# A change to a kernel

A Trainium2 kernel in Tile. Each change is traced through the code before it is run; then its result is given, and at the end why.

## The inputs

From the reference program:

~~~python
D_MODEL = 1024
BATCH = 1
SEQ = 1024
DEPTH = 1
DEC_BATCH = 8
DEC_SEQ = 8
PAST_LEN = 4096
PAGE_SIZE = 128
ATT_HEADS = 16
ATT_KV_HEADS = 4
ATT_GROUP = ATT_HEADS // ATT_KV_HEADS
HEAD_DIM = 64
ATT_WIDTH = ATT_HEADS * HEAD_DIM
KV_WIDTH = ATT_KV_HEADS * HEAD_DIM
WINDOW = 128
CACHE_WIN = min(WINDOW, PAST_LEN)
ROT_DIM = HEAD_DIM // 4
ROPE_THETA = 500000.0
SSM_HEADS = 16
SSM_HEAD_DIM = 64
SSM_WIDTH = SSM_HEADS * SSM_HEAD_DIM
SSM_GROUPS = 2
SSM_HPG = SSM_HEADS // SSM_GROUPS
SSM_GROUP_W = SSM_WIDTH // SSM_GROUPS
D_STATE = 128
CONV_W = 4
SSM_CHUNK = 128
CONV_DIM = SSM_WIDTH + 2 * SSM_GROUPS * D_STATE
MIX_WIDTH = ATT_WIDTH + SSM_WIDTH
IN_PROJ = ATT_WIDTH + 2 * KV_WIDTH + SSM_WIDTH + CONV_DIM + SSM_HEADS
SPLIT_IDX = [ATT_WIDTH, ATT_WIDTH + KV_WIDTH, ATT_WIDTH + 2 * KV_WIDTH,
             ATT_WIDTH + 2 * KV_WIDTH + SSM_WIDTH,
             ATT_WIDTH + 2 * KV_WIDTH + SSM_WIDTH + CONV_DIM]
FF_RAW = -(-8 * D_MODEL // 3)
EPS = 1e-6
def setup_inputs(seed: int = 0) -> dict:
    key = jax.random.key(seed)
    ks = jax.random.split(key, 24)
    def nrm(k, shape, scale):
        return jax.random.normal(k, shape, F32) * scale
    dt0 = jnp.exp(jax.random.uniform(ks[10], (DEPTH, SSM_HEADS), F32, math.log(1e-3), math.log(1e-1)))
    return {
        "x_prompt": nrm(ks[0], (BATCH, SEQ, D_MODEL), 1.0),
        "x_sample": nrm(ks[1], (DEC_BATCH, DEC_SEQ, D_MODEL), 1.0),
        "cache_k_win": nrm(ks[2], (DEPTH, DEC_BATCH, CACHE_WIN, ATT_KV_HEADS, HEAD_DIM), 1.0),
        "cache_v_win": nrm(ks[3], (DEPTH, DEC_BATCH, CACHE_WIN, ATT_KV_HEADS, HEAD_DIM), 1.0),
        "state_conv": nrm(ks[4], (DEPTH, DEC_BATCH, CONV_W - 1, CONV_DIM), 1.0),
        "state_ssm": nrm(ks[5], (DEPTH, DEC_BATCH, SSM_HEADS, SSM_HEAD_DIM, D_STATE), 0.1),
        "g_pre_mix": 1.0 + nrm(ks[6], (DEPTH, D_MODEL), 0.02),
        "w_in": nrm(ks[7], (DEPTH, D_MODEL, IN_PROJ), D_MODEL ** -0.5),
        "attn_sinks": nrm(ks[8], (DEPTH, ATT_HEADS), 1.0),
        "conv_w": nrm(ks[9], (DEPTH, CONV_W, CONV_DIM), CONV_W ** -0.5),
        "conv_b": nrm(ks[11], (DEPTH, CONV_DIM), 0.02),
        "dt_bias": dt0 + jnp.log(-jnp.expm1(-dt0)),
        "a_log": jnp.log(jax.random.uniform(ks[12], (DEPTH, SSM_HEADS), F32, 1.0, 16.0)),
        "d_skip": 1.0 + nrm(ks[13], (DEPTH, SSM_HEADS), 0.02),
        "g_ssm_out": 1.0 + nrm(ks[14], (DEPTH, SSM_WIDTH), 0.02),
        "w_out": nrm(ks[15], (DEPTH, MIX_WIDTH, D_MODEL), MIX_WIDTH ** -0.5),
        "g_post_mix": 1.0 + nrm(ks[16], (DEPTH, D_MODEL), 0.02),
        "g_pre_ffn": 1.0 + nrm(ks[17], (DEPTH, D_MODEL), 0.02),
        "w_gate": nrm(ks[18], (DEPTH, D_MODEL, D_FF), D_MODEL ** -0.5),
        "w_up": nrm(ks[19], (DEPTH, D_MODEL, D_FF), D_MODEL ** -0.5),
        "w_down": nrm(ks[20], (DEPTH, D_FF, D_MODEL), D_FF ** -0.5),
        "g_post_ffn": 1.0 + nrm(ks[21], (DEPTH, D_MODEL), 0.02),
    }
def setup_inputs(seed=0):
    import zlib
    import numpy as np
    out = dict(_drawn_inputs(seed))
    spreads = {}
    factors = {'attn_sinks': 23.313,
     'd_skip': 18.017,
     'g_ssm_out': 3.543,
     'g_post_mix': 3.479,
     'g_pre_ffn': 3.425,
     'g_post_ffn': 16.319}
    for name, (base, spread) in spreads.items():
        noise = np.random.default_rng([zlib.crc32(name.encode()), seed]).standard_normal(out[name].shape)
        drawn = base * np.exp(spread * noise) if base else spread * noise
        out[name] = __import__('jax').numpy.asarray(drawn.astype(out[name].dtype))
    for name, factor in factors.items():
        out[name] = (out[name] * factor).astype(out[name].dtype)
    return out
~~~

## The kernel

This version passes the check below. Parts that the changes do not touch are left out, as marked.

~~~python
import math
from contextlib import ExitStack
import numpy as np
import concourse.bass as bass
import concourse.tile as tile
from concourse import mybir
F32 = mybir.dt.float32
F32R = mybir.dt.float32r
AF = mybir.ActivationFunctionType
ALU = mybir.AluOpType
PSUM = bass.MemoryType.PSUM
DRAM = bass.MemoryType.DRAM
P = 128
DM = 1024
SEQ = 1024
NB = 8
NT = 8
NS = NB * NT
TOK = SEQ + NS
HD = 64
NFF = 22
EPS = 1e-6
CH = [(0, 384), (384, 384), (768, 320)]
FFG = [2, 3, 3, 3, 3, 3, 3, 2]
C_ID, C_MASK, C_CB, C_CBS, C_BLK, C_W = 0, 128, 512, 640, 704, 712
V_GPRE, V_CW, V_CB, V_DSK, V_GSSM, V_GPM, V_GPF, V_GPO, V_SINK, V_SINKS, V_W = (
    0, 8, 56, 68, 76, 84, 92, 100, 108, 124, 125)
def hybrid_layer(ctx, tc, A):
    nc = tc.nc
    v, s, g, t = nc.vector, nc.scalar, nc.gpsimd, nc.tensor
    dma = nc.sync.dma_start
    def pool(name, bufs=1, space=None):
# ... lines 33 to 38 stand in the diff
    sp = ctx.enter_context(pool("small"))
    dr = ctx.enter_context(pool("dram", space=DRAM))
    pp = ctx.enter_context(pool("psum", space=PSUM))
    def ps(tag, name):
        return pp.tile([P, 512], F32, tag=tag, name=name, bufs={"mm": 3, "s": 2, "t": 2, "o": 1}[tag])
    cst = cp.tile([P, C_W], F32, name="cst")
    vec = cp.tile([P, V_W], F32, name="vec")
    ones = cp.tile([P, P], F32, name="ones")
    g.memset(ones, 1.0)
    ident = cst[:, C_ID:C_ID + P]
    def xtile(c, name, dt=F32R):
        return xp.tile([P, 8, CH[c][1]], dt, tag="x", bufs=6, name=name)
    def stage(n, name):
        return sp.tile([P, n], F32, tag="st", bufs=4, name=name)
    def fr(x):
        return x.bitcast(F32)
    def on(e, f):
        (s.copy if e is s else e.tensor_copy)(*f)
    def load_w(src, K, M, name, wq=None):
        with tc.high_priority():
            raw = wp.tile([P, K, M], F32, tag="raw", bufs=4, name=name + "r")
            dma(raw, src)
            hi = (wq or wp).tile([P, K, M], F32R, tag="hi", bufs=3 if wq else 5, name=name + "h")
            lo = (wq or wp).tile([P, K, M], F32R, tag="lo", bufs=3 if wq else 5, name=name + "l")
            s.copy(hi, raw)
            g.tensor_sub(lo, raw, fr(hi))
        return hi, lo
# ... lines 66 to 81 stand in the diff
        r0 = sp.tile([P, n], F32, tag="rs_r", bufs=1, name=name + "r")
        s.activation(r0, mv, AF.Ln)
        s.activation(r0, r0, AF.Exp, scale=-0.5)
        v.tensor_mul(mv, mv, r0)
        v.scalar_tensor_tensor(mv, mv, -0.5, r0, ALU.mult, ALU.mult)
        R = sp.tile([P, n], F32, tag="rs_R", bufs=2, name=name + "R")
        v.scalar_tensor_tensor(R, mv, 1.5, r0, ALU.add, ALU.mult)
        return R
    q_scr = [dr.tile([P, 4, TOK], F32, name="q_scr%d" % p) for p in range(2)]
    k_scr = [dr.tile([P, TOK], F32, name="k_scr%d" % p) for p in range(2)]
    v_scr = [dr.tile([P, TOK], F32, name="v_scr%d" % p) for p in range(2)]
    z_scr = dr.tile([P, 8, TOK], F32, name="z_scr")
    x_scr = dr.tile([P, 8, TOK], F32, name="x_scr")
    y_scr = dr.tile([P, 8, TOK], F32, name="y_scr")
    x2_scr = dr.tile([P, 8, TOK], F32, name="x2_scr")
    ac_scr = dr.tile([16, TOK], F32, name="ac_scr")
    xh, xl = [], []
    with pool("norm") as tp:
        for c, (c0, n) in enumerate(CH):
# ... lines 101 to 109 left out
            ss = ps("o", "ss%d" % c)
# ... lines 111 to 116 left out
            R = rsqrt(ss[:, :n], n, 1.0 / DM, "rs%d" % c)
            h_, l_ = xtile(c, "xh%d" % c), xtile(c, "xl%d" % c)
            for k in range(8):
                e = v if k % 2 else g
                e.tensor_mul(xin[:, k, :], xin[:, k, :], R)
                gk = vec[:, V_GPRE + k:V_GPRE + k + 1]
                s.mul(h_[:, k, :], xin[:, k, :], gk)
                v.scalar_tensor_tensor(l_[:, k, :], xin[:, k, :], gk, fr(h_[:, k, :]), ALU.mult, ALU.subtract)
            xh.append(h_)
            xl.append(l_)
    def xs_of(c):
        return [(xh[c][:, k, :], xl[c][:, k, :]) for k in range(8)]
    def in_proj(i, evac, M=P):
# ... lines 130 to 136 stand in the diff
    bcp = mixp.enter_context(pool("bc"))
    BC = [bcp.tile([P, TOK], F32, name="bc%d" % i) for i in range(4)]
    ADT = bcp.tile([P, 9, 80], F32, name="ADT")
    with pool("dtp") as vp:
        u = vp.tile([16, TOK], F32, name="dt_u")
        e_ = vp.tile([16, TOK], F32, name="dt_e")
        w_ = vp.tile([16, TOK], F32, name="dt_w")
        AD = vp.tile([80, TOK], F32, name="AD")
        dtc = vp.tile([16, 2], F32, name="dtc")
        smk = vp.tile([16, TOK], F32, name="smk16")
# ... lines 147 to 153 stand in the diff
        v.tensor_scalar(w_, e_, 1.0, None, ALU.add)
        v.scalar_tensor_tensor(e_, w_, -1.0, e_, ALU.add, ALU.subtract)
        s.activation(w_, w_, AF.Ln)
        v.tensor_sub(w_, w_, e_)
        v.scalar_tensor_tensor(u, u, 0.0, w_, ALU.max, ALU.add)
        v.tensor_copy(AD[32:48], u)
        v.tensor_scalar(w_, u, dtc[:, 1:2], -1.0, ALU.mult, ALU.mult)
        v.tensor_tensor_scan(AD[0:16], smk, w_, 0.0, ALU.mult, ALU.add)
        dma(ac_scr, AD[0:16])
# ... lines 163 to 168 left out
        for c in range(9):
            nt = P if c < 8 else NS
            tp_ = ps("t", "adT")
            t.transpose(tp_[:nt, :80], AD[:, c * P:c * P + nt], cst[:80, C_ID:C_ID + 80])
            s.copy(ADT[:nt, c, :], tp_[:nt, :80])
    with pool("conv") as cvp:
# ... lines 175 to 179 left out
        def conv_tile(wi, ti, dst):
            buf = cvp.tile([P, SB + 88], F32, tag="cbuf", bufs=2, name="cbuf")
            g.memset(buf[:, 0:3], 0.0)
            sb = buf[:, SB:].rearrange("p (b t) -> p b t", b=NB)
            g.tensor_copy(sb[:, :, 0:3], cvs[:, ti])
            def ev(c, c0, n, o):
                m = min(n, SEQ - c0)
# ... lines 187 to 193 stand in the diff
            cw = V_CW + 4 * ti
            v.tensor_scalar(acc[:, :L], buf[:, 0:L], vec[:, cw:cw + 1], vec[:, V_CB + ti:V_CB + ti + 1], ALU.mult, ALU.add)
            for k in range(1, 4):
                v.scalar_tensor_tensor(acc[:, :L], buf[:, k:k + L], vec[:, cw + k:cw + k + 1], acc[:, :L], ALU.mult, ALU.add)
            s.activation(dst[:, :SEQ], acc[:, :SEQ], AF.Silu)
            s.activation(dst[:, SEQ:].rearrange("p (b t) -> p b t", b=NB),
                         acc[:, SB:].rearrange("p (b t) -> p b t", b=NB)[:, :, 0:8], AF.Silu)
        for i in range(4):
            conv_tile(12 + i, 8 + i, BC[i])
        for i in range(8):
            xo = cvp.tile([P, TOK], F32, tag="xo", bufs=2, name="xo")
            conv_tile(16 + i, i, xo)
            dma(x_scr[:, i, :], xo)
        dma(A["o_conv"], ncv)
    with pool("ssd") as sd, pool("rope") as rp:
# ... lines 209 to 302 stand in the diff
        dma(cosT, A["cos"])
        dma(sinT, A["sin"])
        def rope_evac(dst):
            def f(c, c0, n, o):
                a = rp.tile([P, n], F32, tag="ra", bufs=3, name="ra")
                s.copy(a, o)
                b = rp.tile([P, n], F32, tag="rb", bufs=3, name="rb")
                v.stream_shuffle(b, a, shuf)
                g.tensor_mul(b, b, sinT[:, c0:c0 + n])
                v.tensor_mul(a, a, cosT[:, c0:c0 + n])
                v.tensor_add(a, a, b)
                dma(dst[:, c0:c0 + n], a)
            return f
        def spill_evac(dst):
            def f(c, c0, n, o):
                a = stage(n, "stg")
# ... lines 319 to 330 stand in the diff
    def softmax(ap, mx, name, nh, nsk, sk, tile_w):
        nm = ap.tile([P, nh], F32, tag="nm", bufs=2, name=name + "nm")
        v.scalar_tensor_tensor(nm, mx, -0.125, nsk, ALU.mult, ALU.min)
        es = ap.tile([P, nh], F32, tag="es", bufs=2, name=name + "es")
        v.tensor_add(es, nm, sk)
        s.activation(es, es, AF.Exp)
        den = ap.tile([P, nh], F32, tag="den", bufs=2, name=name + "den")
        for h in range(nh):
            w = tile_w(h)
            s.activation(w, w, AF.Exp, bias=nm[:, h:h + 1], scale=0.125, accum_out=den[:, h:h + 1])
        v.tensor_add(den, den, es)
        v.reciprocal(den, den)
# ... lines 343 to 352 stand in the diff
        kd = ap.tile([P, 2, P], F32, tag="kd", bufs=2, name=nm + "k")
        for hh in range(2):
            dma(kd[HD * hh:HD * hh + HD], k_scr[p][:, b0:b0 + P].rearrange("(e f) t -> f e t", e=2))
        vb = ap.tile([P, P], F32, tag="vb", bufs=2, name=nm + "vb")
        dma(vb, v_scr[p][:, b0:b0 + P])
        vps = ps("t", nm + "vt")
# ... lines 359 to 418 stand in the diff
            dma(kvn[:, p, 0, :], k_scr[p][:, SEQ:])
            dma(kvn[:, p, 1, :], v_scr[p][:, SEQ:])
        nkv = ap.tile([NS, 2, 2 * P], F32, name="nkv")
        s0 = SEQ - CH[2][0]
        OS = [of[2][:, 4 * p:4 * p + 4, s0:].rearrange("p g (b t) -> p g b t", b=NB) for p in range(2)]
        for p in range(2):
            qs = ap.tile([P, 4, NS], F32, tag="qs", bufs=2, name="qs%d" % p)
            dma(qs, q_scr[p][:, :, SEQ:])
            g.memset(Qb[p], 0.0)
            for e in range(2):
                r = slice(HD * e, HD * e + HD)
                for gi in range(4):
                    o = (2 * p + e) * 32 + gi * 8
                    g.tensor_copy(Qb[p][r, :, o:o + 8], qs[r, gi, :].rearrange("p (b t) -> p b t", b=NB))
            for i in range(2):
                tp_ = ps("t", "nkvT")
                t.transpose(tp_[:NS, :P], kvn[:, p, i, :], ident)
                s.copy(nkv[:, i, p * P:p * P + P], tp_[:NS, :P])
        for i, o in enumerate((A["o_ks"], A["o_vs"])):
# ... lines 438 to 477 stand in the diff
        yt, zt = xtile(c, "yt%d" % c, F32), xtile(c, "zt%d" % c, F32)
        for gi in range(2):
            nm = "g%d_%d" % (c, gi)
            ks = slice(4 * gi, 4 * gi + 4)
            yg, zg = yt[:, ks, :], zt[:, ks, :]
            dma(yg, y_scr[:, ks, c0:c0 + n])
            dma(zg, z_scr[:, ks, c0:c0 + n])
            s.activation(zg, zg, AF.Silu)
            g.tensor_mul(yg, yg, zg)
# ... lines 487 to 492 stand in the diff
            for j in range(4):
                k = 4 * gi + j
                gk = vec[:, V_GSSM + k:V_GSSM + k + 1]
                v.tensor_mul(yt[:, k, :], yt[:, k, :], R)
                s.mul(h_[:, k, :], yt[:, k, :], gk)
                v.scalar_tensor_tensor(l_[:, k, :], yt[:, k, :], gk, fr(h_[:, k, :]), ALU.mult, ALU.subtract)
    def split_o(c):
        h_, l_ = xtile(c, "oh%d" % c), xtile(c, "ol%d" % c)
        for kk in range(4):
            ks = slice(2 * kk, 2 * kk + 2)
# ... lines 503 to 541 stand in the diff
            s.mul(h_[:, k, :], mt[:, k, :], gk)
            v.scalar_tensor_tensor(l_[:, k, :], mt[:, k, :], gk, fr(h_[:, k, :]), ALU.mult, ALU.subtract)
    fh, fl = [], []
    def up_chunk(ff, c, wg, wu, hi, lo):
# ... lines 546 to 584 stand in the diff
        for gi, G in enumerate(FFG):
            last = gi == len(FFG) - 1
            if gi > 0:
                th = fpool.tile([P, 3, TOK], F32R, tag="F", bufs=3, name="ffh%d" % gi)
                tl_ = (fp if gi % 2 else fpool).tile([P, 3, TOK], F32R, tag="F", bufs=1 if gi % 2 else 3, name="ffl%d" % gi)
                for i in range(G):
                    ff = ff0 + i
# ... lines 592 to 602 stand in the diff
                    else:
                        v.tensor_add(YP[m][:, c0:c0 + n], YP[m][:, c0:c0 + n], o[:, :n])
            if not last:
                for m in range(8):
                    hi, lo = load_w(A["w_d"][m][:, ff0:ff0 + G, :], G, P, "wd%d_%d" % (gi, m))
                    for c in range(3):
                        down(m, [(hi[:, k, :], lo[:, k, :]) for k in range(G)], c)
            else:
                ws = []
                for m2 in range(4):
                    with tc.high_priority():
                        raw = wp.tile([P, 2, G, P], F32, tag="raw", bufs=4, name="wlr%d" % m2)
                        for a in range(2):
                            dma(raw[:, a], A["w_d"][2 * m2 + a][:, ff0:ff0 + G, :])
                        hi = wp.tile([P, 2, G, P], F32R, tag="hi", bufs=5, name="wlh%d" % m2)
# ... lines 618 to 622 left out
                for c, (c0, n) in enumerate(CH):
                    x2 = xtile(c, "x2r%d" % c, F32)
                    dma(x2, x2_scr[:, :, c0:c0 + n])
                    ss = ps("o", "fin%d" % c)
# ... lines 627 to 631 left out
                    R = rsqrt(ss[:, :n], n, 1.0 / DM, "fin%d" % c)
# ... lines 633 to 641 left out
def _consts():
    f = np.float32
    ar = np.arange(P)
    cst = np.zeros((P, C_W), f)
# ... lines 646 to 675 left out
def _layout(x):
# ... lines 677 to 686 left out
    xs, bcm, dt = w[:, 2560:3584], w[:, 3584:4096], w[:, 4096:4112]
# ... lines 688 to 690 left out
    wa = wo[:1024].reshape(2, 2, 4, HD, DM).transpose(0, 2, 1, 3, 4).reshape(1024, DM)
# ... lines 692 to 695 left out
    vec = [cols(x["g_pre_mix"][0]),
# ... lines 697 to 702 left out
    ck, cv = x["cache_k_win"][0], x["cache_v_win"][0]
# ... lines 704 to 712 left out
    cv = r["o_conv"].transpose(2, 3, 1, 0).reshape(9, 3, 1536)
# ... lines 714 to 731 left out
    for n, sh in _OUTS.items():
# ... lines 733 to 737 left out
~~~

## The check

Each version is built for the chip and then run in the instruction-level simulator with its race detector on. The run must end, and the outputs must be finite and agree with the reference within bounds. A version can fail by a data race, a semaphore race, a deadlock, NaN or inf, wrong values, a read of memory that it has not written, or a refusal by the build. The simulator fills memory that was never written with NaN and refuses most reads of bytes that still belong to an earlier tile. Tile gives a tile its slot at its first write; tiles of one tag take their slots in the order in which the code first writes them, while other ready work may be reordered; a deadlock over slots is found when the kernel is built. The race detector takes semaphore waits and drains, with what follows from them, as order. Queue order serves between TensorE's matmuls and transposes, except in the row-tile case below; on another engine it does not order a compute instruction's write after an earlier compute instruction's read, whatever the distance. It also counts as data races, when nothing orders them, two engines on one PSUM bank and 32-partition quadrant, reads included; two matmuls from different row tiles of one tiling mode into one bank and quadrant; and two Pool instructions in which different Q7 cores both read or both write the same 16 partitions, the cores being counted from each operand's start partition. A wait on an engine's compute instruction covers its earlier compute instructions. Most reads of SBUF or PSUM bytes last written under another tensor's name are refused, padding included.

## Change 1, to the kernel above

~~~diff
--- before.py
+++ after.py
@@ -33,6 +33,7 @@
         if space is None:
             return tc.tile_pool(name=name, bufs=bufs)
         return tc.tile_pool(name=name, bufs=bufs, space=space)
+    ctx.enter_context(tc.manual_schedule(engines={mybir.EngineType.PE}))
     cp = ctx.enter_context(pool("const"))
     wp = ctx.enter_context(pool("ring"))
     xp = ctx.enter_context(pool("xc"))
@@ -66,16 +67,34 @@
     def load_w8(src, M, name, wq=None):
         out = []
         for j in range(2):
-            out.append(load_w(src[:, 4 * j:4 * j + 4, :], 4, M, name + "_%d" % j, wq if j else None))
+            out.append(load_w(src[:, 4 * j:4 * j + 4, :], 4, M, name + "_%d" % j, wq[j] if wq else None))
         return [(out[k // 4][0][:, k % 4, :], out[k // 4][1][:, k % 4, :]) for k in range(8)]
-    def gemm(out, ws, xs):
+    def gemm(out, ws, xs, step=3):
         n = len(ws)
+        cost = 0.0
         for k in range(n):
             wh, wl = ws[k]
             xh, xl = xs[k]
             t.matmul(out, lhsT=wh, rhs=xh, start=k == 0, stop=False)
             t.matmul(out, lhsT=wh, rhs=xl, start=False, stop=False)
             t.matmul(out, lhsT=wl, rhs=xh, start=False, stop=k == n - 1)
+            cost += 3 * out.shape[-1] / 2400.0
+            if k < n - 1 and k % step == step - 1:
+                yield cost
+                cost = 0.0
+        yield cost
+    def run(gen):
+        for _ in gen:
+            pass
+    def weave(mixer, filler):
+        credit = 0.0
+        for gap in mixer:
+            credit += gap
+            while credit > 0:
+                try:
+                    credit -= next(filler)
+                except StopIteration:
+                    break
     def rsqrt(src_ps, n, inv, name):
         mv = sp.tile([P, n], F32, tag="rs_v", bufs=1, name=name + "v")
         v.tensor_scalar(mv, src_ps, inv, EPS, ALU.mult, ALU.add)
@@ -130,7 +149,7 @@
         ws = load_w8(A["w_dt"] if i is None else A["w_in"][i], M, "wi_dt" if i is None else "wi%d" % i)
         for c, (c0, n) in enumerate(CH):
             o = ps("mm", "ip%s_%d" % (i, c))
-            gemm(o[:M, :n], ws, xs_of(c))
+            yield from gemm(o[:M, :n], ws, xs_of(c))
             with tc.high_priority():
                 evac(c, c0, n, o[:M, :n])
     mixp = ctx.enter_context(ExitStack())
@@ -147,7 +166,7 @@
         dma(dtc, A["dtc"])
         dma(smk, A["scanm"])
         g.memset(AD, 0.0)
-        in_proj(None, lambda c, c0, n, o: v.tensor_scalar(u[:, c0:c0 + n], o, dtc[:, 0:1], None, ALU.add), M=16)
+        run(in_proj(None, lambda c, c0, n, o: v.tensor_scalar(u[:, c0:c0 + n], o, dtc[:, 0:1], None, ALU.add), M=16))
         s.activation(dtc[:, 1:2], dtc[:, 1:2], AF.Exp)
         v.scalar_tensor_tensor(e_, u, -1.0, u, ALU.mult, ALU.min)
         s.activation(e_, e_, AF.Exp)
@@ -187,7 +206,7 @@
                 s.copy(buf[:, 3 + c0:3 + c0 + m], o[:, :m])
                 if m < n:
                     s.copy(sb[:, :, 3:], o[:, m:].rearrange("p (b t) -> p b t", b=NB))
-            in_proj(wi, ev)
+            run(in_proj(wi, ev))
             v.tensor_copy(ncv[:, ti, 0, :], buf[:, SEQ:SEQ + 3])
             v.tensor_copy(ncv[:, ti, 1:, :], sb[:, :, 8:11])
             acc = cvp.tile([P, SB + 88], F32, tag="cacc", bufs=2, name="cacc")
@@ -209,94 +228,119 @@
         hT = [None, None]
         def stile(shape, tag, bufs, name):
             return sd.tile(shape, F32, tag=tag, bufs=bufs, name=name)
-        for c in range(9):
+        def ssd_a(c, gi):
             smp = c == 8
             nt = NS if smp else P
             b0 = c * P
-            for gi in range(2):
-                nm = "d%d_%d" % (c, gi)
-                Bt, Ct = BC[gi], BC[2 + gi]
-                xb = stile([P, 4, nt], "xb", 2, nm + "xb")
-                dma(xb, x_scr[:, 4 * gi:4 * gi + 4, b0:b0 + nt])
-                ac = stile([P, 8, nt], "ac", 2, nm + "ac")
-                dma(ac, ac_scr[8 * gi:8 * gi + 8, b0:b0 + nt].partition_broadcast(P))
-                xps = ps("t", nm + "xT")
-                for j in range(4):
-                    t.transpose(xps[:nt, j * P:j * P + P], xb[:, j, :], ident)
-                x3 = xps[:nt].rearrange("p (h d) -> p h d", h=8)
-                xdt = stile([nt, 8, HD], "xdt", 2, nm + "xdt")
-                xtl = stile([nt, 8, HD], "xtl", 2, nm + "xtl")
-                v.tensor_mul(xdt, x3, ADT[:nt, c, 32 + 8 * gi:40 + 8 * gi].unsqueeze(2).broadcast_to([nt, 8, HD]))
-                v.tensor_mul(xtl, x3, ADT[:nt, c, 64 + 8 * gi:72 + 8 * gi].unsqueeze(2).broadcast_to([nt, 8, HD]))
-                bc = ps("t", nm + "bc")
-                t.transpose(bc[:nt, :P], Bt[:, b0:b0 + nt], ident)
-                t.matmul(bc[:nt, P:P + nt], lhsT=Bt[:, b0:b0 + nt], rhs=Ct[:, b0:b0 + nt], start=True, stop=True)
-                bt = stile([nt, P], "bt", 2, nm + "bt")
-                s.copy(bt, bc[:nt, :P])
-                cb = stile([nt, nt], "cb", 2, nm + "cb")
-                mcol = C_CBS if smp else C_CB
-                v.tensor_mul(cb, bc[:nt, P:P + nt], cst[:nt, mcol:mcol + nt])
-                W = stile([nt, 8, nt], "W", 2, nm + "W")
-                for h in range(8):
-                    v.tensor_scalar(W[:, h, :], ac[:nt, h, :], ADT[:nt, c, 8 * gi + h:8 * gi + h + 1], 0.0,
-                                    ALU.subtract, ALU.min)
-                s.activation(W, W, AF.Exp)
-                g.tensor_mul(W, W, cb.unsqueeze(1).broadcast_to([nt, 8, nt]))
-                YI = ps("s", nm + "YI")[:, :4 * nt].rearrange("p (j t) -> p j t", j=4)
-                for h in range(8):
-                    e = h % 2
-                    t.matmul(YI[HD * e:HD * e + HD, h // 2, :], lhsT=xdt[:, h, :], rhs=W[:, h, :], start=True, stop=True)
-                y = stile([P, 4, nt], "y", 2, nm + "y")
-                for j in range(4):
-                    d_ = vec[:, V_DSK + 4 * gi + j:V_DSK + 4 * gi + j + 1]
-                    v.scalar_tensor_tensor(y[:, j, :], xb[:, j, :], d_, YI[:, j, :], ALU.mult, ALU.add)
-                ends = stile([P, 8, NB if smp else 1], "ends", 2, nm + "en")
-                if smp:
-                    s.activation(ends, ac[:, :, 7::8], AF.Exp)
+            nm = "d%d_%d" % (c, gi)
+            Bt, Ct = BC[gi], BC[2 + gi]
+            xb = stile([P, 4, nt], "xb", 2, nm + "xb")
+            dma(xb, x_scr[:, 4 * gi:4 * gi + 4, b0:b0 + nt])
+            ac = stile([P, 8, nt], "ac", 2, nm + "ac")
+            dma(ac, ac_scr[8 * gi:8 * gi + 8, b0:b0 + nt].partition_broadcast(P))
+            xps = ps("t", nm + "xT")
+            for j in range(4):
+                t.transpose(xps[:nt, j * P:j * P + P], xb[:, j, :], ident)
+            x3 = xps[:nt].rearrange("p (h d) -> p h d", h=8)
+            xdt = stile([nt, 8, HD], "xdt", 2, nm + "xdt")
+            xtl = stile([nt, 8, HD], "xtl", 2, nm + "xtl")
+            v.tensor_mul(xdt, x3, ADT[:nt, c, 32 + 8 * gi:40 + 8 * gi].unsqueeze(2).broadcast_to([nt, 8, HD]))
+            v.tensor_mul(xtl, x3, ADT[:nt, c, 64 + 8 * gi:72 + 8 * gi].unsqueeze(2).broadcast_to([nt, 8, HD]))
+            bc = ps("t", nm + "bc")
+            t.transpose(bc[:nt, :P], Bt[:, b0:b0 + nt], ident)
+            t.matmul(bc[:nt, P:P + nt], lhsT=Bt[:, b0:b0 + nt], rhs=Ct[:, b0:b0 + nt], start=True, stop=True)
+            bt = stile([nt, P], "bt", 2, nm + "bt")
+            s.copy(bt, bc[:nt, :P])
+            cb = stile([nt, nt], "cb", 2, nm + "cb")
+            mcol = C_CBS if smp else C_CB
+            v.tensor_mul(cb, bc[:nt, P:P + nt], cst[:nt, mcol:mcol + nt])
+            W = stile([nt, 8, nt], "W", 2, nm + "W")
+            for h in range(8):
+                v.tensor_scalar(W[:, h, :], ac[:nt, h, :], ADT[:nt, c, 8 * gi + h:8 * gi + h + 1], 0.0,
+                                ALU.subtract, ALU.min)
+            s.activation(W, W, AF.Exp)
+            g.tensor_mul(W, W, cb.unsqueeze(1).broadcast_to([nt, 8, nt]))
+            ends = stile([P, 8, NB if smp else 1], "ends", 2, nm + "en")
+            s.activation(ends, ac[:, :, 7::8] if smp else ac[:, :, P - 1:P], AF.Exp)
+            E = None
+            if c > 0:
+                E = stile([P, 4, nt], "E", 2, nm + "E")
+                for e in range(2):
+                    s.activation(E[HD * e:HD * e + HD], ac[HD * e:HD * e + HD, e::2, :], AF.Exp)
+            Bb = None
+            if smp:
+                Bb = stile([NS, NB, P], "W", 2, nm + "Bb")
+                g.tensor_mul(Bb, bt.unsqueeze(1).broadcast_to([NS, NB, P]),
+                             cst[:NS, C_BLK:C_BLK + NB].unsqueeze(2).broadcast_to([NS, NB, P]))
+            return c, gi, xb, xdt, xtl, bt, W, ends, E, Bb
+        def ssd_b(st):
+            c, gi, xb, xdt, xtl, bt, W, ends, E, Bb = st
+            smp = c == 8
+            nt = NS if smp else P
+            b0 = c * P
+            nm = "d%d_%d" % (c, gi)
+            Ct = BC[2 + gi]
+            YI = ps("s", nm + "YI")[:, :4 * nt].rearrange("p (j t) -> p j t", j=4)
+            for h in range(8):
+                e = h % 2
+                t.matmul(YI[HD * e:HD * e + HD, h // 2, :], lhsT=xdt[:, h, :], rhs=W[:, h, :], start=True, stop=True)
+            y = stile([P, 4, nt], "y", 2, nm + "y")
+            for j in range(4):
+                d_ = vec[:, V_DSK + 4 * gi + j:V_DSK + 4 * gi + j + 1]
+                v.scalar_tensor_tensor(y[:, j, :], xb[:, j, :], d_, YI[:, j, :], ALU.mult, ALU.add)
+            x2d = xtl.rearrange("p h d -> p (h d)")
+            yield 1.5
+            if c > 0:
+                YX = ps("s", nm + "YX")[:, :4 * nt].rearrange("p (j t) -> p j t", j=4)
+            if not smp:
+                if c > 0:
+                    for j in range(4):
+                        t.matmul(YX[:, j, :], lhsT=hT[gi][:, j * P:j * P + P], rhs=Ct[:, b0:b0 + nt],
+                                 start=True, stop=True)
+                H = ps("o", nm + "H")
+                t.matmul(H, lhsT=bt, rhs=x2d, start=True, stop=True)
+                hn = stile([P, 512], "hp%d" % gi, 2, nm + "h")
+                if c > 0:
+                    g.tensor_mul(hn.rearrange("p (h d) -> p h d", h=8), hT[gi].rearrange("p (h d) -> p h d", h=8),
+                                 ends.broadcast_to([P, 8, HD]))
+                    v.tensor_add(hn, hn, H)
                 else:
-                    s.activation(ends, ac[:, :, P - 1:P], AF.Exp)
-                if c > 0:
-                    E = stile([P, 4, nt], "E", 2, nm + "E")
-                    for e in range(2):
-                        s.activation(E[HD * e:HD * e + HD], ac[HD * e:HD * e + HD, e::2, :], AF.Exp)
-                    YX = ps("s", nm + "YX")[:, :4 * nt].rearrange("p (j t) -> p j t", j=4)
-                if not smp:
+                    v.tensor_copy(hn, H)
+                hT[gi] = hn
+                if c == 7:
+                    dma(A["o_hp"][gi], hn)
+            else:
+                for b in range(NB):
+                    h0 = stile([P, 512], "h0", 2, nm + "h0")
+                    dma(h0, A["h0T"][gi, b])
+                    for j in range(4):
+                        t.matmul(YX[:, j, b * NT:b * NT + NT], lhsT=h0[:, j * P:j * P + P],
+                                 rhs=Ct[:, b0 + b * NT:b0 + b * NT + NT], start=True, stop=True)
                     H = ps("o", nm + "H")
-                    t.matmul(H, lhsT=bt, rhs=xtl.rearrange("p h d -> p (h d)"), start=True, stop=True)
-                    hn = stile([P, 512], "hp%d" % gi, 2, nm + "h")
-                    if c > 0:
-                        for j in range(4):
-                            t.matmul(YX[:, j, :], lhsT=hT[gi][:, j * P:j * P + P], rhs=Ct[:, b0:b0 + nt],
-                                     start=True, stop=True)
-                        g.tensor_mul(hn.rearrange("p (h d) -> p h d", h=8), hT[gi].rearrange("p (h d) -> p h d", h=8),
-                                     ends.broadcast_to([P, 8, HD]))
-                        v.tensor_add(hn, hn, H)
-                    else:
-                        v.tensor_copy(hn, H)
-                    hT[gi] = hn
-                    if c == 7:
-                        dma(A["o_hp"][gi], hn)
-                else:
-                    Bb = stile([NS, NB, P], "W", 2, nm + "Bb")
-                    g.tensor_mul(Bb, bt.unsqueeze(1).broadcast_to([NS, NB, P]),
-                                 cst[:NS, C_BLK:C_BLK + NB].unsqueeze(2).broadcast_to([NS, NB, P]))
-                    for b in range(NB):
-                        h0 = stile([P, 512], "h0", 2, nm + "h0")
-                        dma(h0, A["h0T"][gi, b])
-                        for j in range(4):
-                            t.matmul(YX[:, j, b * NT:b * NT + NT], lhsT=h0[:, j * P:j * P + P],
-                                     rhs=Ct[:, b0 + b * NT:b0 + b * NT + NT], start=True, stop=True)
-                        H = ps("o", nm + "H")
-                        t.matmul(H, lhsT=Bb[:, b, :], rhs=xtl.rearrange("p h d -> p (h d)"), start=True, stop=True)
-                        hn = stile([P, 512], "hs", 2, nm + "hs")
-                        g.tensor_mul(hn.rearrange("p (h d) -> p h d", h=8), h0.rearrange("p (h d) -> p h d", h=8),
-                                     ends[:, :, b:b + 1].broadcast_to([P, 8, HD]))
-                        v.tensor_add(hn, hn, H)
-                        dma(A["o_hs"][gi, b], hn)
-                if c > 0:
-                    v.tensor_mul(E, E, YX)
-                    g.tensor_add(y, y, E)
-                dma(y_scr[:, 4 * gi:4 * gi + 4, b0:b0 + nt], y)
+                    t.matmul(H, lhsT=Bb[:, b, :], rhs=x2d, start=True, stop=True)
+                    hn = stile([P, 512], "hs", 2, nm + "hs")
+                    g.tensor_mul(hn.rearrange("p (h d) -> p h d", h=8), h0.rearrange("p (h d) -> p h d", h=8),
+                                 ends[:, :, b:b + 1].broadcast_to([P, 8, HD]))
+                    v.tensor_add(hn, hn, H)
+                    dma(A["o_hs"][gi, b], hn)
+                    yield 0.6
+            if c > 0:
+                v.tensor_mul(E, E, YX)
+                g.tensor_add(y, y, E)
+            dma(y_scr[:, 4 * gi:4 * gi + 4, b0:b0 + nt], y)
+        def ssd():
+            yield 11.0
+            prev = None
+            for c in range(9):
+                for gi in range(2):
+                    st = ssd_a(c, gi)
+                    yield 2.5
+                    if prev is not None:
+                        yield from ssd_b(prev)
+                        yield 1.5
+                    prev = st
+            yield 4.0
+            yield from ssd_b(prev)
         shuf = list(range(8, 16)) + list(range(8)) + list(range(16, 32))
         cosT = rp.tile([P, TOK], F32, name="cosT")
         sinT = rp.tile([P, TOK], F32, name="sinT")
@@ -319,12 +363,16 @@
                 s.copy(a, o)
                 dma(dst[:, c0:c0 + n], a)
             return f
-        for p in range(2):
-            in_proj(2 * p, rope_evac(k_scr[p]))
-            in_proj(2 * p + 1, spill_evac(v_scr[p]))
-        for gi in range(4):
+        def kvq():
             for p in range(2):
-                in_proj(4 + 4 * p + gi, rope_evac(q_scr[p][:, gi, :]))
+                yield from in_proj(2 * p, rope_evac(k_scr[p]))
+                yield from in_proj(2 * p + 1, spill_evac(v_scr[p]))
+            for gi in range(4):
+                for p in range(2):
+                    yield from in_proj(4 + 4 * p + gi, rope_evac(q_scr[p][:, gi, :]))
+        f = kvq()
+        weave(ssd(), f)
+        run(f)
     mixp.close()
     fpool = ctx.enter_context(pool("fbuf"))
     of = [fpool.tile([P, 8, n], F32, tag="F", bufs=3, name="of%d" % c) for c, (c0, n) in enumerate(CH)]
@@ -343,10 +391,9 @@
         for h in range(nh):
             w = tile_w(h)
             v.tensor_scalar_mul(w, w, den[:, h:h + 1])
-    def block(ap, n, p, KW, vts):
+    def blk_a(ap, n, p, KW, vts):
         b0 = n * P
         slot = n % 2
-        nk = 2 if n else 1
         nm = "a%d_%d" % (n, p)
         qb = ap.tile([P, 4, P], F32, tag="qb", bufs=2, name=nm + "q")
         dma(qb, q_scr[p][:, :, b0:b0 + P])
@@ -359,60 +406,91 @@
         t.transpose(vps[:, :P], vb, ident)
         VT = ap.tile([P, P], F32, tag="VT%d" % p, bufs=3, name=nm + "V")
         s.copy(VT, vps[:, :P])
-        vts[p][slot] = VT
+        vts[p][n] = VT
         khi, klo = KW[:, 0, :, slot, :], KW[:, 1, :, slot, :]
         s.copy(khi, kd)
         v.tensor_sub(klo, kd, fr(khi))
-        Sms = [ap.tile([P, 4, 2 * P], F32, tag="Sm", bufs=3, name=nm + "S%d" % e) for e in range(2)]
+        Aqs = []
+        for e in range(2):
+            r = slice(HD * e, HD * e + HD)
+            ro = slice(HD * (1 - e), HD * (1 - e) + HD)
+            Aq = ap.tile([P, 4, P], F32R, tag="Aq", bufs=4, name=nm + "A")
+            s.copy(Aq[r], qb[r])
+            g.tensor_sub(Aq[ro], qb[r], fr(Aq[r]))
+            Aqs.append(Aq)
+        return Aqs
+    def blk_b(ap, n, p, KW, Aqs):
+        slot = n % 2
+        nk = 2 if n else 1
+        nm = "a%d_%d" % (n, p)
+        Sms = [ap.tile([P, 4, 2 * P], F32, tag="Sm", bufs=4, name=nm + "S%d" % e) for e in range(2)]
         mx = ap.tile([P, 8], F32, tag="mx", bufs=2, name=nm + "mx")
         mcol = C_MASK + (P if slot else 0)
         W = nk * P
         for e in range(2):
-            Sm = Sms[e]
-            r = slice(HD * e, HD * e + HD)
-            ro = slice(HD * (1 - e), HD * (1 - e) + HD)
-            Aq = ap.tile([P, 4, P], F32R, tag="Aq", bufs=2, name=nm + "A")
-            s.copy(Aq[r], qb[r])
-            g.tensor_sub(Aq[ro], qb[r], fr(Aq[r]))
             for g2 in range(2):
                 sq_ = ps("s", nm + "s").rearrange("p (a k) -> p a k", a=2)
                 for a in range(2):
                     gi = 2 * g2 + a
                     h = 4 * e + gi
                     for j in range(2):
-                        t.matmul(sq_[:, a, :W], lhsT=Aq[:, gi, :], rhs=KW[:, j, e, :nk, :].rearrange("p s k -> p (s k)"),
+                        t.matmul(sq_[:, a, :W], lhsT=Aqs[e][:, gi, :], rhs=KW[:, j, e, :nk, :].rearrange("p s k -> p (s k)"),
                                  start=j == 0, stop=j == 1)
-                    v.tensor_tensor_reduce(Sm[:, gi, :W], sq_[:, a, :W], cst[:, mcol:mcol + W],
+                    v.tensor_tensor_reduce(Sms[e][:, gi, :W], sq_[:, a, :W], cst[:, mcol:mcol + W],
                                            1.0, -3.0e38, ALU.add, ALU.max, mx[:, h:h + 1])
+                yield 0.7
         softmax(ap, mx, nm, 8, nsink[:, 8 * p:8 * p + 8], vec[:, V_SINK + 8 * p:V_SINK + 8 * p + 8],
                 lambda h: Sms[h // 4][:, h % 4, :W])
+        return Sms
+    def blk_c(ap, n, p, vts, Sms):
+        b0 = n * P
+        nk = 2 if n else 1
+        nm = "a%d_%d" % (n, p)
         op = ps("o", nm + "o")
         for kt in range(nk):
+            PTs = []
             for e in range(2):
                 tp_ = ps("t", nm + "t")
                 for gi in range(4):
                     t.transpose(tp_[:, gi * P:gi * P + P], Sms[e][:, gi, kt * P:kt * P + P], ident)
                 PT = ap.tile([P, 512], F32, tag="PT", bufs=3, name=nm + "PT")
                 on(s if e else v, (PT, tp_))
-                t.matmul(op[HD * e:HD * e + HD, :], lhsT=vts[p][kt][:, HD * e:HD * e + HD], rhs=PT,
+                PTs.append(PT)
+            yield 1.2
+            VT = vts[p][n if n % 2 == kt else n - 1]
+            for e in range(2):
+                t.matmul(op[HD * e:HD * e + HD, :], lhsT=VT[:, HD * e:HD * e + HD], rhs=PTs[e],
                          start=kt == 0, stop=kt == nk - 1)
         c = min(n // 3, 2)
         o0 = b0 - CH[c][0]
         s.copy(of[c][:, 4 * p:4 * p + 4, o0:o0 + P], op.rearrange("p (a q) -> p a q", a=4))
+        yield 1.0
     nsink = sp.tile([P, 17], F32, name="nsink")
     v.tensor_scalar_mul(nsink, vec[:, V_SINK:V_SINK + 17], -1.0)
     for p in range(2):
         dma(A["o_kp"][p], k_scr[p][:, SEQ - P:SEQ])
         dma(A["o_vp"][p], v_scr[p][:, SEQ - P:SEQ])
-    with pool("att") as ap:
+    def z_proj():
+        for i in range(8):
+            yield from in_proj(24 + i, spill_evac(z_scr[:, i, :]))
+    def attention(ap):
         KWs = [ap.tile([P, 2, 2, 2, P], F32R, name="KW%d" % p) for p in range(2)]
-        vts = [[None, None], [None, None]]
-        for n in range(8):
-            for p in range(2):
-                block(ap, n, p, KWs[p], vts)
-        for i in range(8):
-            in_proj(24 + i, spill_evac(z_scr[:, i, :]))
-    with pool("atts") as ap:
+        vts = [{}, {}]
+        blocks = [(n, p) for n in range(8) for p in range(2)]
+        yield 6.0
+        Aq = {blocks[0]: blk_a(ap, 0, 0, KWs[0], vts)}
+        Sm = {}
+        for i, (n, p) in enumerate(blocks):
+            yield 2.0
+            Sm[n, p] = yield from blk_b(ap, n, p, KWs[p], Aq.pop((n, p)))
+            if i + 1 < len(blocks):
+                n1, p1 = blocks[i + 1]
+                Aq[n1, p1] = blk_a(ap, n1, p1, KWs[p1], vts)
+            if i > 0:
+                yield from blk_c(ap, *blocks[i - 1], vts, Sm.pop(blocks[i - 1]))
+        yield 5.0
+        yield from blk_c(ap, *blocks[-1], vts, Sm.pop(blocks[-1]))
+    def att_sample(ap):
         Qb = [ap.tile([P, NB, P], F32, name="Qb%d" % p) for p in range(2)]
         kvn = ap.tile([P, 2, 2, NS], F32, name="kvn")
         for p in range(2):
@@ -438,40 +516,53 @@
             dma(o[:, 0:P - NT, :], (A["ck_nat"], A["cv_nat"])[i][:, NT:, :])
             for b in range(NB):
                 dma(o[b, P - NT:, :], nkv[b * NT:b * NT + NT, i, :])
+        prev = None
         for b in range(NB):
-            nm = "as%d" % b
-            ck = ap.tile([P, 2, P], F32, tag="ck", bufs=2, name=nm + "ck")
-            cv = ap.tile([P, 2 * P], F32, tag="cv", bufs=2, name=nm + "cv")
-            mk = ap.tile([P, 192], F32, tag="mk", bufs=2, name=nm + "mk")
-            dma(ck, A["ckT"][b])
-            dma(cv, A["cv_nat"][b])
-            dma(mk, A["smask"][b])
-            scs = ps("s", nm + "s")
-            for p in range(2):
-                t.matmul(scs[:, :P], lhsT=Qb[p][:, b, :], rhs=ck[:, p, :], start=p == 0, stop=p == 1)
-            for p in range(2):
-                t.matmul(scs[:, P:192], lhsT=Qb[p][:, b, :], rhs=kvn[:, p, 0, :], start=p == 0, stop=p == 1)
-            Ss = ap.tile([P, 192], F32, tag="Ss", bufs=2, name=nm + "S")
-            mx = ap.tile([P, 1], F32, tag="mxs", bufs=2, name=nm + "mx")
-            v.tensor_tensor_reduce(Ss, scs[:, :192], mk, 1.0, -3.0e38, ALU.add, ALU.max, mx)
-            softmax(ap, mx, nm, 1, nsink[:, 16:17], vec[:, V_SINKS:V_SINKS + 1], lambda h: Ss)
-            tp_ = ps("t", nm + "t")
-            t.transpose(tp_[:, :P], Ss[:, :P], ident)
-            t.transpose(tp_[:NS, P:2 * P], Ss[:, P:192], ident)
-            PT = ap.tile([P, 2 * P], F32, tag="PTs", bufs=2, name=nm + "PT")
-            s.copy(PT[:, :P], tp_[:, :P])
-            s.copy(PT[:NS, P:], tp_[:NS, P:2 * P])
-            op = ps("o", nm + "o")
-            for p in range(2):
-                t.matmul(op[:, p * 64:p * 64 + 64], lhsT=cv[:, p * P:p * P + P], rhs=PT[:, p * 64:p * 64 + 64],
-                         start=True, stop=False)
-                t.matmul(op[:, p * 64:p * 64 + 64], lhsT=nkv[:, 1, p * P:p * P + P],
-                         rhs=PT[:NS, P + p * 64:P + p * 64 + 64], start=False, stop=True)
-            for p in range(2):
-                for e in range(2):
-                    r = slice(HD * e, HD * e + HD)
-                    o0 = p * 64 + e * 32
-                    v.tensor_copy(OS[p][r, :, b, :], op[r, o0:o0 + 32].rearrange("p (g t) -> p g t", g=4))
+            st = smp_a(ap, b, Qb, kvn)
+            yield 2.0
+            if prev is not None:
+                smp_b(ap, *prev, nkv, OS)
+                yield 1.0
+            prev = (b,) + st
+        yield 3.0
+        smp_b(ap, *prev, nkv, OS)
+    def smp_a(ap, b, Qb, kvn):
+        nm = "as%d" % b
+        ck = ap.tile([P, 2, P], F32, tag="ck", bufs=2, name=nm + "ck")
+        cv = ap.tile([P, 2 * P], F32, tag="cv", bufs=2, name=nm + "cv")
+        mk = ap.tile([P, 192], F32, tag="mk", bufs=2, name=nm + "mk")
+        dma(ck, A["ckT"][b])
+        dma(cv, A["cv_nat"][b])
+        dma(mk, A["smask"][b])
+        scs = ps("s", nm + "s")
+        for p in range(2):
+            t.matmul(scs[:, :P], lhsT=Qb[p][:, b, :], rhs=ck[:, p, :], start=p == 0, stop=p == 1)
+        for p in range(2):
+            t.matmul(scs[:, P:192], lhsT=Qb[p][:, b, :], rhs=kvn[:, p, 0, :], start=p == 0, stop=p == 1)
+        Ss = ap.tile([P, 192], F32, tag="Ss", bufs=2, name=nm + "S")
+        mx = ap.tile([P, 1], F32, tag="mxs", bufs=2, name=nm + "mx")
+        v.tensor_tensor_reduce(Ss, scs[:, :192], mk, 1.0, -3.0e38, ALU.add, ALU.max, mx)
+        softmax(ap, mx, nm, 1, nsink[:, 16:17], vec[:, V_SINKS:V_SINKS + 1], lambda h: Ss)
+        return Ss, cv
+    def smp_b(ap, b, Ss, cv, nkv, OS):
+        nm = "as%d" % b
+        tp_ = ps("t", nm + "t")
+        t.transpose(tp_[:, :P], Ss[:, :P], ident)
+        t.transpose(tp_[:NS, P:2 * P], Ss[:, P:192], ident)
+        PT = ap.tile([P, 2 * P], F32, tag="PTs", bufs=2, name=nm + "PT")
+        s.copy(PT[:, :P], tp_[:, :P])
+        s.copy(PT[:NS, P:], tp_[:NS, P:2 * P])
+        op = ps("o", nm + "o")
+        for p in range(2):
+            t.matmul(op[:, p * 64:p * 64 + 64], lhsT=cv[:, p * P:p * P + P], rhs=PT[:, p * 64:p * 64 + 64],
+                     start=True, stop=False)
+            t.matmul(op[:, p * 64:p * 64 + 64], lhsT=nkv[:, 1, p * P:p * P + P],
+                     rhs=PT[:NS, P + p * 64:P + p * 64 + 64], start=False, stop=True)
+        for p in range(2):
+            for e in range(2):
+                r = slice(HD * e, HD * e + HD)
+                o0 = p * 64 + e * 32
+                v.tensor_copy(OS[p][r, :, b, :], op[r, o0:o0 + 32].rearrange("p (g t) -> p g t", g=4))
     def gate(c, hl):
         c0, n = CH[c]
         h_, l_ = hl
@@ -487,6 +578,7 @@
             s.activation(zg, yg, AF.Square)
             g.tensor_add(zg[:, 0:2, :], zg[:, 0:2, :], zg[:, 2:4, :])
             g.tensor_add(zg[:, 0, :], zg[:, 0, :], zg[:, 1, :])
+            yield 8.0
             ss = ps("o", nm + "ss")
             t.matmul(ss[:, :n], ones, zg[:, 0, :], start=True, stop=True)
             R = rsqrt(ss[:, :n], n, 1.0 / 512, nm)
@@ -503,39 +595,38 @@
             s.copy(h_[:, ks, :], of[c][:, ks, :])
             v.tensor_sub(l_[:, ks, :], of[c][:, ks, :], fr(h_[:, ks, :]))
         return h_, l_
-    def out_proj(c, sh, oh):
+    def out_proj(c, sh, oh, mt):
         n = CH[c][1]
-        mt = fpool.tile([P, 8, n], F32, tag="F", bufs=3, name="mix%d" % c)
         for m in range(8):
             o = ps("mm", "op%d_%d" % (m, c))
             wa = load_w8(A["w_oa"][m], P, "woa%d_%d" % (c, m))
             wb = load_w8(A["w_os"][m], P, "wos%d_%d" % (c, m))
             xa = [(oh[0][:, k, :], oh[1][:, k, :]) for k in range(8)]
             xb = [(sh[0][:, k, :], sh[1][:, k, :]) for k in range(8)]
-            gemm(o[:, :n], wa + wb, xa + xb)
+            yield from gemm(o[:, :n], wa + wb, xa + xb)
             with tc.high_priority():
                 s.copy(mt[:, m, :], o[:, :n])
-        return mt
     def chain(c, mt, kp, h_, l_):
         c0, n = CH[c]
         def sumsq(name):
-            ss = ps("o", name)
             acc = kp.tile([P, n], F32, tag="acc", bufs=2, name=name + "a")
             s.activation(acc, mt[:, 0, :], AF.Square)
             for k in range(1, 8):
                 sq = kp.tile([P, n], F32, tag="sq", bufs=2, name=name + "q")
                 s.activation(sq, mt[:, k, :], AF.Square)
                 g.tensor_add(acc, acc, sq)
+            yield 14.0
+            ss = ps("o", name)
             t.matmul(ss[:, :n], ones, acc, start=True, stop=True)
             return rsqrt(ss[:, :n], n, 1.0 / DM, name)
-        R = sumsq("pm%d" % c)
+        R = yield from sumsq("pm%d" % c)
         for k in range(8):
             xr = kp.tile([P, n], F32, tag="xr", bufs=3, name="xr")
             dma(xr, A["xT"][:, k, c0:c0 + n])
             v.tensor_mul(mt[:, k, :], mt[:, k, :], R)
             v.scalar_tensor_tensor(mt[:, k, :], mt[:, k, :], vec[:, V_GPM + k:V_GPM + k + 1], xr, ALU.mult, ALU.add)
             dma(x2_scr[:, k, c0:c0 + n], mt[:, k, :])
-        R = sumsq("pf%d" % c)
+        R = yield from sumsq("pf%d" % c)
         for k in range(8):
             (g if k % 2 else v).tensor_mul(mt[:, k, :], mt[:, k, :], R)
             gk = vec[:, V_GPF + k:V_GPF + k + 1]
@@ -546,39 +637,63 @@
         c0, n = CH[c]
         xs = [(fh[c][:, k, :], fl[c][:, k, :]) for k in range(8)]
         og = ps("mm", "og%d_%d" % (ff, c))
-        gemm(og[:, :n], wg, xs)
+        yield from gemm(og[:, :n], wg, xs)
         sg = stage(n, "sg")
         with tc.high_priority():
             s.activation(sg, og[:, :n], AF.Silu)
         ou = ps("s", "ou%d_%d" % (ff, c))
-        gemm(ou[:, :n], wu, xs)
+        yield from gemm(ou[:, :n], wu, xs)
         with tc.high_priority():
             v.tensor_mul(sg, sg, ou[:, :n])
             s.copy(hi[:, c0:c0 + n], sg)
             v.tensor_sub(lo[:, c0:c0 + n], sg, fr(hi[:, c0:c0 + n]))
-    s_hl = [None] * 3
-    s_hl[0] = (xtile(0, "sh0"), xtile(0, "sl0"))
-    gate(0, s_hl[0])
-    tl = []
+    s_hl, o_hl, mix = [None] * 3, [None] * 3, [None] * 3
+    def f_tiles(c):
+        mix[c] = fpool.tile([P, 8, CH[c][1]], F32, tag="F", bufs=3, name="mix%d" % c)
+    def op(c):
+        yield from out_proj(c, s_hl[c], o_hl[c], mix[c])
+    with pool("att") as ap:
+        zf = z_proj()
+        am = attention(ap)
+        weave(am, zf)
+        run(zf)
+        s_hl[0] = (xtile(0, "sh0"), xtile(0, "sl0"))
+        run(gate(0, s_hl[0]))
+    with pool("atts") as ap:
+        run(att_sample(ap))
     with pool("chain") as kp:
-        o_hl = split_o(0)
-        for c in range(3):
-            mt = out_proj(c, s_hl[c], o_hl)
-            if c < 2:
-                s_hl[c + 1] = ((kp if c == 0 else xp).tile([P, 8, CH[c + 1][1]], F32R, tag="x", bufs=2 if c == 0 else 6, name="sh%d" % (c + 1)),
-                               (kp if c == 0 else xp).tile([P, 8, CH[c + 1][1]], F32R, tag="x", bufs=2 if c == 0 else 6, name="sl%d" % (c + 1)))
-                gate(c + 1, s_hl[c + 1])
-                o_hl = split_o(c + 1)
+        o_hl[0] = split_o(0)
+        f_tiles(0)
+        run(op(0))
+        s_hl[1] = tuple(kp.tile([P, 8, CH[1][1]], F32R, tag="x", bufs=2, name="s1%d" % i) for i in range(2))
+        def ch(c):
             fh.append(xtile(c, "fh%d" % c))
             fl.append(xtile(c, "fl%d" % c))
-            chain(c, mt, kp, fh[c], fl[c])
+            yield from chain(c, mix[c], kp, fh[c], fl[c])
+        run(gate(1, s_hl[1]))
+        o_hl[1] = split_o(1)
+        f_tiles(1)
+        f = op(1)
+        weave(ch(0), f)
+        run(f)
+        s_hl[2] = (xtile(2, "sh2"), xtile(2, "sl2"))
+        run(gate(2, s_hl[2]))
+        o_hl[2] = split_o(2)
+        f_tiles(2)
+        f = op(2)
+        weave(ch(1), f)
+        run(f)
         th = fpool.tile([P, 3, TOK], F32R, tag="F", bufs=3, name="ffh0")
         tl_ = fpool.tile([P, 3, TOK], F32R, tag="F", bufs=3, name="ffl0")
-        wq = [None, kp]
-        w0 = [(load_w8(A["w_g"][i], P, "wg%d" % i, wq[i]), load_w8(A["w_u"][i], P, "wu%d" % i, wq[i])) for i in range(2)]
-        for c in range(3):
-            for i in range(2):
-                up_chunk(i, c, w0[i][0], w0[i][1], th[:, i, :], tl_[:, i, :])
+        w0 = [(load_w8(A["w_g"][i], P, "wg%d" % i, (kp, kp) if i else None),
+               load_w8(A["w_u"][i], P, "wu%d" % i, (None, kp) if i else None)) for i in range(2)]
+        def first_up():
+            for c in range(3):
+                for i in range(2):
+                    yield from up_chunk(i, c, w0[i][0], w0[i][1], th[:, i, :], tl_[:, i, :])
+        f = first_up()
+        weave(ch(2), f)
+        run(f)
     with pool("ffn") as fp:
         YP = [fp.tile([P, TOK], F32, name="YP%d" % m) for m in range(8)]
         ff0 = 0
@@ -592,11 +707,11 @@
                     wg = load_w8(A["w_g"][ff], P, "wg%d" % ff)
                     wu = load_w8(A["w_u"][ff], P, "wu%d" % ff)
                     for c in range(3):
-                        up_chunk(ff, c, wg, wu, th[:, i, :], tl_[:, i, :])
+                        run(up_chunk(ff, c, wg, wu, th[:, i, :], tl_[:, i, :]))
             def down(m, ws, c):
                 c0, n = CH[c]
                 o = ps("t", "od%d_%d_%d" % (gi, m, c))
-                gemm(o[:, :n], ws, [(th[:, i, c0:c0 + n], tl_[:, i, c0:c0 + n]) for i in range(G)])
+                run(gemm(o[:, :n], ws, [(th[:, i, c0:c0 + n], tl_[:, i, c0:c0 + n]) for i in range(G)]))
                 with tc.high_priority():
                     if gi == 0:
                         s.copy(YP[m][:, c0:c0 + n], o[:, :n])
~~~

### Trace

1. The hunks, in order.
 - Entry: `tc.manual_schedule(engines={mybir.EngineType.PE})`.
 - `load_w8` takes a pair `wq[j]`; `gemm` becomes a generator; `run` and `weave` are new.
 - `in_proj` is a generator, and its callers use `run`.
 - SSD is split into `ssd_a` and `ssd_b`, skewed by one block and woven with `kvq` (tags xb, ac, W, E, hp, h0; PSUM t, s, o, mm).
 - Attention is split into `blk_a`, `blk_b`, `blk_c`. Aq goes from 2 to 4 buffers, Sm from 3 to 4, and `vts` is indexed by n. `z_proj` is woven in.
 - Sample attention is split into `smp_a` and `smp_b`.
 - `gate`, `out_proj`, `chain` and `up_chunk` are generators. The tail is reordered (x, F, hi/lo rings).

2. Does an interrupted `gemm` lose its sum? Its group stays open in one "mm" bank across a yield. The mixers write only banks of tags t, s and o. The Trainium skill's PSUM page limits the clearing by a first matmul to its own bank and quadrants. No mixer allocates "mm", so the partial sum stands. No yield lies inside a `tc.high_priority()` block.

3. SSD order: a0, a1, b0, a2, b1, ..., a15, b14, a16, b15, a17, b16, b17. xb, xdt, xtl, bt, E and ends have two slots. a(i+2) follows b(i), so each slot's last reader is already written in the code. `ac` is read only in `ssd_a`. `hT[gi]` is read by YX and the g multiply in b(c,gi), after b(c-1,gi) set it; c=0 skips YX. YX takes "s" after YI, whose reader is the `y` operation. H takes the only "o", freed by `v.tensor_add(hn, hn, H)` or `tensor_copy`.

4. Tag "W" at the sample blocks gets three or four users. At a16, W15 is live, W16 takes W14's slot, and Bb16 waits for YI of b15. That YI needs only W15 and xdt15, so it proceeds. At a17, W17 waits for W16, whose reader is YI of b16, written after a17. Does TensorE stop at a17? Its instructions there are the transposes of xb17 and the B block and the C·B matmul. Their evacuations go to xdt17, xtl17, bt17 and cb17, whose slots are free after b15 or need only cb15 finished. None needs W17. YI of b16 then frees W16, W17 is written, Bb17 follows the last H of b16, and b17 runs. Vector work for W17 can wait while other ready vector work goes ahead. There is no cycle.

5. Weave with `kvq`: one `in_proj` holds 2 hi and 2 lo tiles of 5. Weights depend on DMA, ScalarE and Pool copies, not on later TensorE work. The evacuation uses ra/rb (3) or st (4). The final `run(f)` finishes `kvq`, and `ssd` ends with `ssd_b(prev)` for (8,1).

6. Attention order: a0, b0, a1, b1, a2, c0, b2, a3, c1, ..., b15, c14, c15. Sm has 2 tiles per block: at b(i+1) blocks i and i+1 fill 4 slots, and c(i) precedes b(i+2). Aq has blocks i and i+1 in 4 slots. VT for one p: a(n+1,p) precedes c(n,p), which reads n and n-1, so three are live in 3 slots.

7. Is the VT picked the right one? n=0, kt=0: 0 % 2 == 0, VT 0. n=3: kt=0 gives n-1=2, kt=1 gives 3. n=4: kt=0 gives 4, kt=1 gives 3. This matches K slot n%2 and mask column `P if slot else 0`. n=7 gives 6 and 7. The next write into `KWs[p]` by `blk_a` (n+1,p) is after `blk_b` (n,p) in code, and Tile tracks that write after read.

8. PT has 3 slots: kt=0 uses two, and kt=1 uses the third plus the first, freed by the kt=0 matmul. That matmul stands before the kt=1 transposes. "t" has two slots, each emptied by a copy into PT. In `op`, e=0 and e=1 cover partitions 0–63 and 64–127, separate quadrants, so interleaved groups over kt do not clear each other.

9. Space during "att", bytes per partition. cst+vec+ones is 3860; ring 8192+10240+10240=28672; x 6·12288=73728; small 6144+1536+1536+3072+68=12356; F 3·13056=39168; sum 157784. att: KW 8192, qb 4096, kd 2048, vb 1024, VT 3072, Sm 16384, Aq 8192, PT 6144, small columns 256; sum 49408. Total 207192, against about 208 KiB=212992. The slack is about 5.8 kB, and few tiles carry padding. It fits. "chain" keeps its earlier tags and sizes.

10. Sample attention: a0, a1, b0, a2, b1, ... cv and Ss have 2 slots and are read in `smp_b` before the third is written. `prev` is (b, Ss, cv), matching `smp_b(ap, b, Ss, cv, nkv, OS)`. `nkv`, `kvn` and `Qb` are written before the loop.

11. Tag "x", 6 slots. After `run(zf)` the xh/xl tiles are dead, and gate 0 needs yt, zt, sh0, sl0. Chunk 1's sh is in `kp`. During weave(ch(0), op(1)), oh1, ol1, fh0, fl0 are live: 4. Gate 2 has fh0, fl0, yt2, zt2, sh2, sl2: 6. Then oh2, ol2 replace yt2, zt2: 6. ch(1) now writes fh1 while op(2) still reads sh2, sl2, oh2, ol2. Does fixed TensorE order deadlock? fh1's writers are on ScalarE and VectorE and wait for the last matmul of op(2). That matmul needs weights, "mm" evacuations into mix2, and nothing from fh1. No TensorE instruction depends on fh1 until `first_up`. It resolves.

12. Tag "F", 3 slots: of0..2, mix0, mix1, mix2, ffh0, ffl0. mix c takes a slot after `split_o(c)`. ffh0 follows mix0's last read in ch(0), ffl0 follows mix1's in ch(1), and mix2 stays for ch(2).

13. Can `first_up` read fh2 before `chain` writes it? ch(2) yields 14 and 14 before those writes. One 384-column gemm costs 3·384/2400·8=3.84, in parts 1.44, 1.44, 0.96. Chunks 0 and 1 contain 8 gemms, 30.72. The filler stops at the first total at or above 28: 7·3.84+1.44=28.32, inside the eighth gemm. Chunk 2 begins only after 30.72, so fh2 and fl2 are written first in code. This closes, with 2.4 to spare.

14. Ring in `first_up`: wg0 2, wu0 2, wu1's first half 1 in `wp`, so 5 of 5; wg1 2 and wu1's second half 1 in `kp`, so 3 of 3. All eight are held until chunk 2. The old split put 6 in `wp`, which would need TensorE to run ahead; the new pair (kp, kp) for wg1 removes that need.

15. FFN groups run up, then down, with no skew: ffh1 takes mix2's slot and later groups reuse finished ones. The last group's ws hold 4 of 5. Lines 627–641 are left out; the printed part shows no wait on later TensorE work.

16. Weighing: fixed TensorE order makes slot deadlock the main danger. The W ring at the sample blocks, fh1 during op(2), and the hi/lo rings all resolve. The riskiest new read is fh2 in `first_up`, closed by 28.32 < 30.72. Left over is the unseen behaviour of `manual_schedule`. The forecast is a pass.

Verdict before the run: it passes the check (chance of passing: 82 in 100).

### Result

The version passed the check.

## Why change 1 passed

A near version deadlocked:

~~~text
DeadlockException: Deadlock detected!
Tile xr_9616 (needed by I-9617, InstDMACopy from kernel.py::625) is waiting for a slot of tag 'xr' (without tag= or offset=, a tile's tag is its name) of pool 'chain' (bufs=3); all of that tag's slots are held by xr_9601, xr_9606, xr_9611.
Tile wu1_0h_9454 (needed by I-9456, InstTensorCopy from kernel.py::64) is waiting for a slot of tag 'hi' of pool 'ring' (bufs=5); all of that tag's slots are held by wg0_0h_9418, wg0_1h_9424, wg1_0h_9442, wu0_0h_9430, wu0_1h_9436.
[cut]
~~~

From that version to this one:

~~~diff
--- before.py
+++ after.py
@@ -68,5 +68,5 @@
         out = []
         for j in range(2):
-            out.append(load_w(src[:, 4 * j:4 * j + 4, :], 4, M, name + "_%d" % j, wq if j else None))
+            out.append(load_w(src[:, 4 * j:4 * j + 4, :], 4, M, name + "_%d" % j, wq[j] if wq else None))
         return [(out[k // 4][0][:, k % 4, :], out[k // 4][1][:, k % 4, :]) for k in range(8)]
     def gemm(out, ws, xs, step=3):
@@ -686,6 +686,6 @@
         th = fpool.tile([P, 3, TOK], F32R, tag="F", bufs=3, name="ffh0")
         tl_ = fpool.tile([P, 3, TOK], F32R, tag="F", bufs=3, name="ffl0")
-        wq = [None, kp]
-        w0 = [(load_w8(A["w_g"][i], P, "wg%d" % i, wq[i]), load_w8(A["w_u"][i], P, "wu%d" % i, wq[i])) for i in range(2)]
+        w0 = [(load_w8(A["w_g"][i], P, "wg%d" % i, (kp, kp) if i else None),
+               load_w8(A["w_u"][i], P, "wu%d" % i, (None, kp) if i else None)) for i in range(2)]
         def first_up():
             for c in range(3):
~~~

The riskiest place is the weight ring read by `first_up`. It loops over chunks outermost, so all eight hi half-tiles stay live into chunk 2. `manual_schedule` fixes TensorE in written order.

The near version put six halves in `ring`: both of wg0 and wu0, and the first halves of wg1 and wu1. The message shows five slots held and `wu1_0h_9454` waiting. A slot frees only at chunk 2's last read of wg0. That read stands behind chunk 0's wu1 matmuls, which need the missing half. The rule comes from the code (`bufs=5` and the fixed order) and from the message.

The lines now read `(kp, kp) if i else None` for wg1 and `(None, kp) if i else None` for wu1, with `wq[j]` in `load_w8`. That gives `ring` 2+2+1=5 of 5 and `chain` 2+1=3 of 3; the lo tiles count the same.

The xr wait is likely a consequence. `ch(2)` yields 14.0 first, and three gemms cost only 11.52, so the fourth, wu1's, starts ahead of the `ones` matmul. R, which releases xr, needs that matmul.

The kernel before the change also put six halves in `wp`. There TensorE was not manually ordered, so the ready wg0 matmuls of chunks 1 and 2 could run first and free slots.

On a chip. No chip run of this version is shown, and a pass in the simulator leaves that open.

The trace in hindsight. The forecast was right. Step 14 decided it: it counted 5 of 5 and 3 of 3 and said the old split "would need TensorE to run ahead". Step 2 is false where it says the open group "stays open in one "mm" bank": the woven `up_chunk` also opens `ou = ps("s", ...)` across yields. It is harmless because its mixer, `ch(2)`, allocates only "o". Step 1 is false where it says that the callers of `in_proj` use `run`: `kvq` and `z_proj` use `yield from`. Step 11 is false where it says that the writers of fh1 wait for the last matmul of op(2): the gemm of m=7 reads oh2 and ol2 only in its first eight k steps, so their two slots free there. Neither slip changes the forecast. Recounted and correct: 157784, 49408 and 207192 bytes, and 28.32 against 30.72. Step 15 left lines 627–641 open, and step 16 left `manual_schedule` open; the pass settles both for the build and the simulator only.

To carry over. When a change fixes TensorE's order, count for each weight tag and pool how many tiles the woven consumer keeps live at once, and check that no slot is freed only by a matmul written after the one that needs it.
